# A change to a kernel

A Trainium2 kernel in raw Bass. Each change is traced through the code before it is run; then its result is given, and at the end why.

## The inputs

From the reference program:

~~~python
D_MODEL = 1024
BATCH = 1
SEQ = 256
DEPTH = 2
N_MIXERS = 2
N_DIFF = (DEPTH + 1) // 2
N_RET = DEPTH // 2
DA_HEADS = 8
DA_HEAD_DIM = 64
DA_V_DIM = 2 * DA_HEAD_DIM
Q_BLOCK = 128
RET_HEADS = 4
RET_DK = 256
RET_DV = 512
RET_CHUNK = 128
N_EXPERTS = 64
TOP_K = 8
N_GROUPS = 8
TOPK_GROUPS = 4
EXPERT_FF = 256
SHARED_FF = 256
ROUTED_SCALE = 2.5
DISPATCH_BLOCK = 128
EPS = 1e-6
kernel_name = "hybrid_diffattn_retnet_moe_adaln"
_drawn_inputs = setup_inputs
def setup_inputs(seed: int = 0) -> dict:
    key = jax.random.key(seed)
    ks = jax.random.split(key, 25)
    D, F, SF, E = D_MODEL, EXPERT_FF, SHARED_FF, N_EXPERTS
    nrm = lambda k, shape, s: jax.random.normal(k, shape, jnp.float32) * s
    gain = lambda k, shape: 1.0 + 0.02 * jax.random.normal(k, shape, jnp.float32)
    ret_in = 2 * RET_HEADS * RET_DK + 2 * RET_HEADS * RET_DV
    return {
        "x": nrm(ks[0], (BATCH, SEQ, D), 1.0),
        "c": nrm(ks[1], (BATCH, D), 1.0),
        "norm_mix": gain(ks[2], (DEPTH, D)),
        "norm_ffn": gain(ks[3], (DEPTH, D)),
        "ada_w": nrm(ks[4], (DEPTH, D, 6 * D), 0.5 * D ** -0.5),
        "ada_b": nrm(ks[5], (DEPTH, 6 * D), 0.02),
        "da_w_in": nrm(ks[6], (N_DIFF, D, 6 * DA_HEADS * DA_HEAD_DIM), D ** -0.5),
        "da_w_out": nrm(ks[7], (N_DIFF, DA_HEADS * DA_V_DIM, D), (DA_HEADS * DA_V_DIM) ** -0.5),
        "da_lq1": nrm(ks[8], (N_DIFF, DA_HEAD_DIM), 0.1),
        "da_lk1": nrm(ks[9], (N_DIFF, DA_HEAD_DIM), 0.1),
        "da_lq2": nrm(ks[10], (N_DIFF, DA_HEAD_DIM), 0.1),
        "da_lk2": nrm(ks[11], (N_DIFF, DA_HEAD_DIM), 0.1),
        "da_subln": gain(ks[12], (N_DIFF, DA_V_DIM)),
        "ret_w_in": nrm(ks[13], (N_RET, D, ret_in), D ** -0.5),
        "ret_w_out": nrm(ks[14], (N_RET, RET_HEADS * RET_DV, D), (RET_HEADS * RET_DV) ** -0.5),
        "ret_gn": gain(ks[15], (N_RET, RET_HEADS * RET_DV)),
        "router_w": nrm(ks[16], (DEPTH, D, E), D ** -0.5),
        "router_b": nrm(ks[17], (DEPTH, E), 0.01),
        "exp_w1": nrm(ks[18], (DEPTH, E, D, F), D ** -0.5),
        "exp_w3": nrm(ks[19], (DEPTH, E, D, F), D ** -0.5),
        "exp_w2": nrm(ks[20], (DEPTH, E, F, D), F ** -0.5),
        "sh_w1": nrm(ks[21], (DEPTH, D, SF), D ** -0.5),
        "sh_w3": nrm(ks[22], (DEPTH, D, SF), D ** -0.5),
        "sh_w2": nrm(ks[23], (DEPTH, SF, D), SF ** -0.5),
        "final_norm": gain(ks[24], (D,)),
    }
def setup_inputs(seed=0):
    import zlib
    import numpy as np
    out = dict(_drawn_inputs(seed))
    spreads = {}
    factors = {'da_lk1': 4.382, 'da_lq2': 4.776, 'ret_gn': 6.727, 'final_norm': 2.847}
    for name, (base, spread) in spreads.items():
        noise = np.random.default_rng([zlib.crc32(name.encode()), seed]).standard_normal(out[name].shape)
        drawn = base * np.exp(spread * noise) if base else spread * noise
        out[name] = __import__('jax').numpy.asarray(drawn.astype(out[name].dtype))
    for name, factor in factors.items():
        out[name] = (out[name] * factor).astype(out[name].dtype)
    return out
~~~

## The kernel

This version passes the check below. Parts that the changes do not touch are left out, as marked.

~~~python
import math
from contextlib import ExitStack
import concourse.bass as bass
from concourse import mybir
F32 = mybir.dt.float32
BF16 = mybir.dt.bfloat16
F32R = mybir.dt.float32r
I32 = mybir.dt.int32
ALU = mybir.AluOpType
ACT = mybir.ActivationFunctionType
AX_X = mybir.AxisListType.X
P = 128
# ... lines 13 to 15 left out
SLOTS = 64
# ... lines 17 to 24 left out
MIX0 = [kind * 4 + part for part in range(4) for kind in range(3)]
# ... lines 26 to 42 left out
def trunk(nc, x, c, norm_mix, norm_ffn, ada_w, ada_b, da_w_in, da_w_out, da_lq1, da_lk1, da_lq2, da_lk2,
          da_subln, ret_w_in, ret_w_out, ret_gn, router_w, router_b, exp_w1, exp_w3, exp_w2,
          sh_w1, sh_w3, sh_w2, final_norm, out):
    _, T, D = x.shape
    TC, KD = T // P, D // P
# ... lines 48 to 51 left out
    NH = D // 512
# ... lines 53 to 59 left out
    with ExitStack() as ctx:
# ... lines 61 to 69 left out
        X = sb("X", [P, TC, D])
# ... lines 71 to 77 left out
        arena, arena_r = sb2("arena", 12288)
        ident = sb("ident", [P, P])
        upper = sb("upper", [P, P], BF16)
        ones = sb("ones", [P, P], BF16)
        ident16 = sb("ident16", [P, P], BF16)
# ... lines 83 to 89 left out
        before = sb("before", [P, GROUPS, GROUPS])
# ... lines 91 to 108 left out
        banks = [ctx.enter_context(nc.psum_tensor(f"bank{i}", [P, 512], F32)) for i in range(8)]
        mod_dram = nc.dram_tensor("mod_dram", [DEPTH, 6, D], F32, kind="Internal").ap()
# ... lines 111 to 143 left out
        first_high = (mods_r[:, 3 * D:5 * D], HH_r[:, 0:2 * D], arena_r[:, 10240:12288])
        def high_of(key):
            kind, l, i = key
            return first_high[i] if (kind, l) == ("mix_in", 1) and i < 3 else high[kind, l][i % 2]
        rw_hi = arena_r[:, 8192:9216].rearrange("p (k m) -> p k m", k=KD)
        rw_lo = arena_r[:, 9216:10240].rearrange("p (k m) -> p k m", k=KD)
        da_junk = mods[:, 5 * D + 256:5 * D + 512].rearrange("p (b d) -> p b d", b=2)
        ret_junk = mods[:, 5 * D:5 * D + 256].bitcast(BF16)
        parts = arena[:, 0:3072].bitcast(BF16).rearrange("p (c r d) -> p c r d", c=TC, r=3)
        xg = arena[:, 8832:9856].rearrange("p (k n) -> p k n", k=KD)
        y = arena_r[:, 3072:5120].rearrange("p (r d) -> p r d", r=2)
        S = arena_r[:, 5120:5376]
        Pg = arena[:, 5376:5504].bitcast(BF16).rearrange("p (c n) -> p c n", c=TC)
        sg = arena[:, 5760:6272]
        eh = arena[:, 6272:6528].rearrange("p (b n) -> p b n", b=2)
        ehT = arena[:, 6528:6784].rearrange("p (b n) -> p b n", b=2)
        marks = arena[:, 10210:10212]
        wparts = arena[:, 9888:10080].bitcast(BF16).rearrange("p (e c r) -> p c e r", c=TC, r=3)
        wparts_of = arena[:, 9888:10080].bitcast(BF16)
        wsel = arena[:, 5680:5686].bitcast(BF16).rearrange("p (j c r) -> p c j r", c=TC, r=3)
        wsel_of = arena[:, 5680:5686].bitcast(BF16)
        keys = arena[0:E, 5504:5568]
        above = arena[0:E, 5568:5632]
        at_rank = arena[0:E, 5632:5664].bitcast(BF16)
        key_own = arena[0:E, 5664:5665]
        rank_own = arena[0:E, 5665:5666]
        count_own = arena[0:E, 5666:5667].bitcast(BF16)
        expert_at = arena[0:1, 5504:5568].bitcast(I32)
        limits = arena[0:1, 7808:8032].rearrange("a (i y m) -> a i y m", y=2, m=7)
        limits_row = arena[0:1, 7808:8032].rearrange("a (q m) -> a q m", m=7)
        over = arena[0:1, 7552:7776].rearrange("a (q m) -> a q m", m=7)
        wrest = arena[:, 7808:7936].rearrange("p (c e) -> p c e", c=TC)
        scoreT = arena[:, 6784:7040]
        w_slot = arena[:, 10208:10209]
# ... lines 178 to 219 left out
        scored, s_ready, exp_done, a_ready, a_turned, aT_ready, pv_done, o_ready = (
            sem(n) for n in ("scored", "s_ready", "exp_done", "a_ready", "a_turned", "aT_ready", "pv_done", "o_ready"))
        o_meansq, o_root, o_normed, o_turned, oT_unused = (
            sem(n) for n in ("o_meansq", "o_root", "o_normed", "o_turned", "oT_ready"))
        o_sumsq = sem("o_sumsq")
        lam_sums, lam_exp = sem("lam_sums"), sem("lam_exp")
        decay_arg, decay_exp, decay_ready = sem("decay_arg"), sem("decay_exp"), sem("decay_ready")
        out_done, first_rows_out, x_new = sem("out_done"), sem("first_rows_out"), sem("x_new")
        part_hi, rest_ready, part_mid, parts_ready = (sem(n) for n in ("part_hi", "rest_ready", "part_mid", "parts_ready"))
        scoresT_ready, weights_ready = sem("scoresT_ready"), sem("weights_ready")
        logits_done, scores_ready, chosen_ready, ranks_done, route_ready = (
            sem(n) for n in ("logits_done", "scores_ready", "chosen_ready", "ranks_done", "route_ready"))
# ... lines 232 to 238 stand in the diff
        routed_done = sem("routed_done")
        dve_step = sem("dve_step")
        written = sem("written")
        def tile_src(key):
            kind, l, i = key
            if kind == "ada":
                s, q = i // 4, i % 4
                return ada_w[l].rearrange("(p k) n -> p k n", k=KD)[:, 2 * q:2 * q + 2, s * D:(s + 1) * D]
            if kind == "mix_in":
                w, at = (da_w_in[0], MIX0[i]) if l == 0 else (ret_w_in[0], i)
                return w.rearrange("(p k) n -> p k n", k=KD)[:, :, at * 256:(at + 1) * 256]
            if kind == "mix_out":
# ... lines 251 to 270 left out
        proj0_bank = {i: banks[7 * (n % 2)] for n, (kind, i) in enumerate(turns) if kind == "proj"}
        proj1_bank = {i: banks[3 + ((i + 3) % 4 if i < 16 else (i + 1) % 2)] for i in range(24)}
        ada_bank = {k: banks[7 * (n % 2)] for n, (kind, k) in enumerate(turns) if kind == "ada"}
# ... lines 274 to 289 left out
        def _(sp):
# ... lines 291 to 307 left out
            def pair_used(l, t, q):
                if t == 0:
                    passes_of(l, q)
                if t in (0, 4):
                    sp.wait_ge(U[l]["up_done" if t == 0 else "down1"], sp.snap(units[l], min_val=1, max_val=255))
# ... lines 313 to 362 left out
        def _(pool):
# ... lines 364 to 377 left out
            step(nc.gpsimd.memset(ident[:, :], 0.0))
            step(nc.gpsimd.affine_select(out=ident[:, :], in_=ident[:, :], compare_op=ALU.not_equal, fill=1.0, base=0,
# ... lines 380 to 384 left out
            nc.gpsimd.tensor_copy(ident16[:, :], ident[:, :])
# ... lines 386 to 395 left out
            for first, last, rank0 in BIG_RANKS:
                nc.gpsimd.iota(rank_at[:, first:last, 0:2], pattern=[[2, last - first], [1, 2]], base=rank0, channel_multiplier=0,
# ... lines 398 to 465 left out
            for l in range(DEPTH):
# ... lines 467 to 476 left out
                if l == 1:
                    pool.wait_ge(x_new, 6)
                    pool.dma_start(gains[:, 4, :], final_norm.rearrange("(a d) -> a d", a=1).broadcast_to([P, D])
                                   ).then_inc(last_gain, 16)
                pool.wait_ge(route_ready, l + 1)
                unit = pool.alloc_register(f"pool_unit{l}")
                pool.reg_mov(unit, 0)
                with pool.Fori(0, STEPS) as it:
                    for kind in range(2):
                        n = pool.value_load(npass[0:1, bass.ds(it * 2 + kind, 1)], min_val=1, max_val=(4, 8)[kind])
                        pair = [pool.value_load(expert_at[0:1, bass.ds(it * 4 + 2 * kind + j, 1)], min_val=0, max_val=E - 1)
                                for j in range(2)]
                        with pool.Fori(0, n) as i:
                            g = pool.snap(unit, min_val=0, max_val=254)
                            pool.wait_ge(u["S_turned"], g + 1)
                            for j in range(2):
                                ins = nc.gpsimd.tensor_tensor(
                                    rk[:, TC * j:TC * j + TC], rank.rearrange("p e c -> p (e c)")[:, bass.ds(pair[j] * TC, TC)],
                                    pass_base.rearrange("p a b -> p (a b)")[:, bass.ds(i * TC + 4 * TC * kind, TC)], ALU.add)
                            ins.then_inc(u["cols_ready"], 1)
                            pool.wait_ge(weights_ready, l + 1)
                            for j in range(2):
                                nc.gpsimd.tensor_copy(wsel_of[:, 6 * j:6 * j + 6], wparts_of[:, bass.ds(pair[j] * 6, 6)])
                            pool.wait_ge(u["cols_ready"], g + 1)
                            pool.reg_add(unit, unit, 1)
                            for j in range(2):
                                for tc in range(TC):
                                    m = TC * j + tc
                                    if kind == 0:
                                        ins = nc.gpsimd.tensor_scalar(Pg[:, tc, SLOTS * j:SLOTS * (j + 1)], slot_no[:, :],
                                                                      rk[:, m:m + 1], None, ALU.is_equal)
                                    else:
                                        ins = nc.gpsimd.tensor_scalar(
                                            Pg[:, tc, :].rearrange("p (b j s) -> p j b s", b=2, j=2)[:, j],
                                            slot_no[:, 0:SLOTS // 2].unsqueeze(1).to_broadcast([P, 2, SLOTS // 2]),
                                            rk[:, m:m + 1], None, ALU.is_equal)
                            ins.then_inc(u["onehot_ready"], 1)
                if l == 0:
                    pool.wait_ge(routed_done, 2)
# ... lines 516 to 529 left out
        def _(act):
# ... lines 531 to 537 left out
            def load_root_table():
                nc.scalar.activation(lexp[:, 0:1], ident[:, 0:1], ACT.Sqrt)
# ... lines 540 to 555 left out
            def evict_hT():
# ... lines 557 to 566 left out
                def round_high(m):
# ... lines 568 to 571 left out
                    nc.scalar.copy(hT_hi[:, 2 * m:2 * m + 2, :], hT_full[:, 2 * m:2 * m + 2, :]).then_inc(hT_rounded, 1)
# ... lines 573 to 581 left out
            def round_w(*key):
                if key in split:
                    arrived(act, where[key])
                    nc.scalar.copy(high_of(key), slot(where[key])).then_inc(w_hi, 1)
# ... lines 586 to 594 left out
            def evict_proj(dst, func=None):
# ... lines 596 to 598 left out
                if func is None:
                    nc.scalar.copy(dst, src).then_inc(proj_out, 1)
# ... lines 601 to 608 left out
            def round_rw(l):
                act.wait_ge(late_consts_in, 16 * 5)
                act.wait_ge(rows_stored, 192)
                nc.scalar.copy(rw_hi, rw[:, :, :]).then_inc(rw_rounded, 1)
            def moe(l):
                norm_stats()
                round_w("shared", l, 1)
                nc.scalar.activation(lexp[:, 0:1], ident[:, 0:1], ACT.Sigmoid)
                release_ada(7 if l == 0 else 9)
                evict_hT()
                def part_high(tc):
                    nc.scalar.copy(parts[:, tc, 0, :], h[:, tc, :]).then_inc(part_hi, 1)
# ... lines 621 to 624 left out
                nc.scalar.activation(lexp[:, 0:1], ident[:, 0:1], ACT.Silu)
                act.wait_ge(sh_up, l + 1)
                nc.scalar.activation(sg, banks[0][:, :], ACT.Silu).then_inc(sh_silu, 1)
                release(2)
                for tc in range(TC):
                    act.wait_ge(rest_ready, TC * l + tc + 1)
                    nc.scalar.copy(parts[:, tc, 1, :], h[:, tc, :]).then_inc(part_mid, 1)
# ... lines 632 to 635 left out
                unit = act.alloc_register(f"act_unit{l}")
                act.reg_mov(unit, 0)
                with act.Fori(0, STEPS) as it:
                    for kind in range(2):
                        n = act.value_load(npass[0:1, bass.ds(it * 2 + kind, 1)], min_val=1, max_val=(4, 8)[kind])
                        F = (256, P)[kind]
                        with act.Fori(0, n):
                            g = act.snap(unit, min_val=0, max_val=254)
                            act.wait_ge(u["gathered"], g * 2 + 1)
                            for k in range(4):
                                to, got = xg[:, k, :], banks[2][:, P * k:P * k + P]
                                if kind == 1:
                                    to = to.rearrange("p (b n) -> p b n", b=2)
# ... lines 649 to 661 stand in the diff
                            act.reg_add(unit, unit, 1)
            def evict_aT(n):
                act.wait_ge(a_turned, n + 1)
                W = P * (1 + n % 2)
                nc.scalar.copy(da_aT[:, n % 2, 0:1 + n % 2, :], banks[5 + n % 2][:, 0:W].rearrange("p (b q) -> p b q", q=P)
                               ).then_inc(aT_ready, 1)
            def square_o(n):
                act.wait_ge(o_ready, n + 1)
                if n >= 2:
                    act.wait_ge(o_sumsq, n - 1)
                nc.scalar.activation(da_junk[:, n % 2, :], da_o[:, n % 2, n // 2, :], ACT.Square,
                                     accum_out=ss[:, DA_HEADS * (n % 2) + n // 2:DA_HEADS * (n % 2) + n // 2 + 1]
                                     ).then_inc(o_sumsq, 1)
# ... lines 675 to 685 left out
            def exps(n):
                W = P * (1 + n % 2)
# ... lines 688 to 728 left out
            def round_oT(m):
                act.wait_ge(oT_full, m + 1)
                nc.scalar.copy(da_oT[:, 512 * m:512 * m + 512], oT_full_at[0][:, 512 * m:512 * m + 512]).then_inc(oT_hi, 1)
# ... lines 732 to 768 left out
            nc.scalar.copy(raw2_1, ada_bank[8][:, 0:256]).then_inc(bank_rows_read, 1)
# ... lines 770 to 783 left out
            def keep_head(hd):
                for qb in range(TC):
# ... lines 786 to 790 left out
                    nc.scalar.copy(ret_o[:, qb, hd, :], banks[5 + qb][:, :]).then_inc(o_ready, 1)
            def round_yT(hd):
                act.wait_ge(oT_full, 4 + 4 * (hd + 1))
                nc.scalar.copy(ret_yT[:, :, hd, :], oT_full_at[1][:, 1024 * hd:1024 * hd + 1024].rearrange("p (c d) -> p c d", c=2)
# ... lines 795 to 833 left out
        def _(pe):
# ... lines 835 to 846 left out
            def turn_h():
                for tc in range(TC):
                    pe.wait_ge(h_ready, TC * norms[0] + tc + 1)
                    for m in range(4):
                        for kk in range(2):
                            ins = nc.tensor.transpose(
                                banks[m][:, T * kk + P * tc:T * kk + P * tc + P],
                                h[:, tc, P * (2 * m + kk):P * (2 * m + kk + 1)], ident[:, :])
# ... lines 855 to 860 left out
            def product(out, a, b, first, last):
                for i, (x1, x2) in enumerate(((0, 0), (0, 1), (1, 0))):
                    ins = nc.tensor.matmul(out, a[x1], b[x2], start=(first and i == 0), stop=(last and i == 2),
                                           skip_group_check=True)
# ... lines 865 to 888 left out
            def mix_out(l, i, tiles, src):
# ... lines 890 to 896 left out
                for b, tc in blocks:
                    for hf in range(NH):
                        ins = product(banks[4 + NH * tc + hf][:, :], src(2 * i + b, tc),
                                      [w[:, b, 512 * hf:512 * hf + 512] for w in ws], i == 0 and b == 0,
# ... lines 901 to 909 left out
            def moe(l):
# ... lines 911 to 920 left out
                for i in range(2):
                    if i == 0:
                        pe.wait_ge(scoresT_ready, l + 1)
                        for tc in range(TC):
                            ins = nc.tensor.transpose(banks[2][:, T + P * tc:T + P * tc + P], scoreT[:, P * tc:P * tc + P],
                                                      ident[:, :])
# ... lines 927 to 946 left out
                                             ).then_inc(experts_placed, 1)
                        for k in range(KD):
                            ins = product(banks[i][:, 256 * b:256 * b + 256], [w[:, k, b, :] for w in ws],
                                          [x[:, k, :] for x in hTs], k == 0, k == KD - 1)
                ins.then_inc(sh_up, 1)
                pe.wait_ge(sh_ready, l + 1)
                arrived(pe, where["shared", l, 2])
                w = tile_out(where["shared", l, 2])
                for tc in range(TC):
                    for hf in range(NH):
                        for b in range(2):
                            ins = nc.tensor.matmul(banks[4 + NH * tc + hf][:, :], shT[:, b, P * tc:P * tc + P],
                                                   w[:, b, 512 * hf:512 * hf + 512], start=(b == 0), stop=False,
# ... lines 960 to 971 stand in the diff
                unit = pe.alloc_register(f"pe_unit{l}")
                pe.reg_mov(unit, 0)
                def step_of(it, nth):
                    for kind in range(2):
                        p = 2 * nth + kind
                        t0 = MOE0[l] + 6 * (p - p // 3)
                        if p % 3 < 2:
                            w13 = [ring[(t0 + 2 * j) % RING // 2][:, :] for j in range(2)]
                            w2 = [slot(t0 + 4 + j) for j in range(2)]
                        else:
                            w13, w2 = third_w13, third[4:6]
                        w13 = [w.rearrange("p (w k n) -> p k w n", w=2, k=KD) for w in w13]
                        w2 = [w.rearrange("p (b n) -> p b n", b=2) for w in w2]
                        lanes = [(0, 0), (0, 1)] if kind == 0 else [(0, 0), (0, 1), (1, 0), (1, 1)]
                        W = P // len(lanes)
# ... lines 987 to 990 left out
                                pe.wait_ge(third_in[t], it * 32 + 16 * (10 * l + p // 3 + 1))
                        n = pe.value_load(npass[0:1, bass.ds(it * 6 + p, 1)], min_val=1, max_val=(4, 8)[kind])
                        with pe.Fori(0, n):
                            g = pe.snap(unit, min_val=0, max_val=254)
                            pe.wait_ge(u["onehot_ready"], g + 1)
                            for half in range(2):
                                if half == 1:
                                    pe.wait_ge(u["bank0_read"], g + 1)
                                for kk in range(4):
                                    for tc in range(TC):
                                        for r in range(3):
                                            ins = nc.tensor.matmul(
                                                banks[2 - 2 * half][:, P * kk:P * kk + 2 * W],
                                                parts[:, tc, r, P * (4 * half + kk):P * (4 * half + kk + 1)],
                                                Pg[:, tc, 0:2 * W], start=(tc == 0 and r == 0), stop=(tc == TC - 1 and r == 2))
# ... lines 1006 to 1021 stand in the diff
                                        arrived_now(2 * j + 1)
                                    if kind == 0:
                                        ins = nc.tensor.matmul(banks[1][W * i:W * i + W, :], xg[:, k, W * i:W * i + W],
                                                               w13[j][:, k, :, :], start=(k == 0), stop=(k == KD - 1))
                                    else:
                                        ins = nc.tensor.matmul(banks[1][W * i:W * i + W, 0:256], xg[:, k, W * i:W * i + W],
# ... lines 1028 to 1043 stand in the diff
                                            ins = nc.tensor.matmul(banks[hf][W * j:W * j + W, :], ehT[:, b, W * j:W * j + W],
                                                                   w2[j][:, b, 512 * hf:512 * hf + 512], start=(b == 0), stop=(b == 1))
                                else:
                                    for i, (b, j) in enumerate(lanes):
                                        if hf == 0 and b == 0:
                                            arrived_now(4 + j)
                                        ins = nc.tensor.matmul(banks[hf][W * i:W * i + W, :], ehT[:, 0, W * i:W * i + W],
                                                               w2[j][:, b, 512 * hf:512 * hf + 512], start=True, stop=True,
                                                               tile_position=(0, W * i))
                                ins.then_inc(u["down0" if hf == 0 else "down1"], 1)
                            pe.reg_add(unit, unit, 1)
                with pe.Fori(0, STEPS // 3) as it:
                    for r in range(3):
                        step_of(it, r)
                step_of(STEPS // 3, 0)
                total = pe.snap(unit, min_val=PAIRS, max_val=255)
# ... lines 1060 to 1067 stand in the diff
            turn_h()
            ada(0, 1, banks[4][:, 256:512])
            pe.wait_ge(row0_ready, 2)
            for s in range(2):
                for k in range(KD):
                    for q in range(4):
                        ins = nc.tensor.matmul(banks[5][32 * q:32 * q + 32, KD * s + k:KD * s + k + 1],
                                               mrow0[:, s, k:256:KD], ident[:, 32 * q:32 * q + 1], start=True, stop=True)
            ins.then_inc(rows0_turned, 1)
            def bank_read(n):
                if n >= 0:
                    kind, i = turns[n]
                    pe.wait_ge(proj_out if kind == "proj" else bank_rows_read, i + 1)
# ... lines 1081 to 1100 left out
            def turn_a(n):
# ... lines 1102 to 1104 left out
                for kb in range(1 + n % 2):
                    ins = nc.tensor.transpose(banks[5 + n % 2][:, P * kb:P * kb + P], da_a[:, n % 2, P * kb:P * kb + P], ident[:, :])
# ... lines 1107 to 1156 left out
            def turn_o(m):
                for hh in range(2):
                    for tc in range(TC):
                        ins = nc.tensor.transpose(oT_bank[m][:, T * hh + P * tc:T * hh + P * tc + P], da_o[:, tc, 2 * m + hh, :],
                                                  ident[:, :])
# ... lines 1162 to 1216 left out
            def ret_turn(hd):
                for half in range(2):
# ... lines 1219 to 1221 left out
                    for j in range(2):
                        d = P * (2 * half + j)
                        for tc in range(TC):
                            ins = nc.tensor.transpose(yT_bank[n][:, T * j + P * tc:T * j + P * tc + P],
                                                      ret_o[:, tc, hd, d:d + P], ident[:, :])
# ... lines 1227 to 1262 left out
        def _(dve):
# ... lines 1264 to 1272 left out
            def norm_root(last=False):
                n = norms[0]
                for tc in range(TC):
                    dve.wait_ge(root, TC * n + tc + 1)
                    step(nc.vector.reciprocal(rs[:, tc:tc + 1], rs[:, tc:tc + 1]))
                    if last:
                        nc.vector.scalar_tensor_tensor(out=h[:, tc, :], in0=X[:, tc, :], scalar=rs[:, tc:tc + 1],
                                                       in1=gains[:, 4, :], op0=ALU.mult, op1=ALU.mult).then_inc(h_ready, 1)
                    else:
                        nc.vector.tensor_scalar(h[:, tc, :].rearrange("t (k p) -> t k p", k=KD),
                                                X[:, tc, :].rearrange("t (p k) -> t k p", k=KD), rs[:, tc:tc + 1], None, ALU.mult
# ... lines 1284 to 1289 left out
            def evict_hT():
                n = norms[0] - 1
                def evict(m):
                    dve.wait_ge(h_turned, 4 * n + m + 1)
                    for kk in range(2):
                        k = 2 * m + kk
                        ins = nc.vector.tensor_scalar(hT_full[:, k, :], banks[m][:, T * kk:T * kk + T],
                                                      mod_T[:, n // 2, 3 * (n % 2) + 1, k:k + 1],
                                                      mod_T[:, n // 2, 3 * (n % 2), k:k + 1], ALU.mult, ALU.add)
# ... lines 1299 to 1312 left out
            def update_x(gate, done):
                for tc in range(TC):
                    dve.wait_ge(*done[tc])
                    for hf in range(NH):
                        ins = nc.vector.tensor_tensor(h[:, tc, 512 * hf:512 * hf + 512], banks[4 + NH * tc + hf][:, :],
                                                      gains[:, gate, 512 * hf:512 * hf + 512], ALU.mult)
# ... lines 1319 to 1323 left out
            def moe(l):
# ... lines 1325 to 1348 left out
                for tc in range(TC):
                    ins = nc.vector.tensor_tensor(cmp2[:, tc, :, :], cmp2[:, tc, :, :], before[:, :, :], ALU.mult)
# ... lines 1351 to 1353 left out
                step(nc.vector.tensor_scalar(grank, grank, TOPG - 0.5, -FAR, ALU.is_gt, ALU.mult))
# ... lines 1355 to 1366 left out
                dve.wait_ge(ranks_done, l + 1)
                nc.vector.scalar_tensor_tensor(out=choice, in0=banks[3][:, 0:TC * E].rearrange("p (c e) -> p c e", c=TC),
                                               scalar=1.0, in1=chosen, op0=ALU.add, op1=ALU.mult)
                nc.vector.scalar_tensor_tensor(out=key_own, in0=banks[3][0:E, 3 * E:3 * E + 1], scalar=float(E), in1=key_col[:, :],
                                               op0=ALU.mult, op1=ALU.add)
                nc.vector.tensor_copy(count_own[:, 0:1], banks[3][0:E, 3 * E:3 * E + 1])
                step(nc.vector.scalar_tensor_tensor(out=keys, in0=banks[3][0:E, 2 * E:3 * E], scalar=float(E), in1=key_row[:, :],
                                                    op0=ALU.mult, op1=ALU.add))
                step(nc.vector.tensor_scalar(above, keys, key_own, None, ALU.is_gt))
                step(nc.vector.tensor_reduce(rank_own, above, AX_X, ALU.add))
                nc.vector.tensor_scalar(at_rank, rank_at.rearrange("e i m -> e (i m)"), rank_own, None, ALU.is_equal
                                        ).then_inc(at_rank_ready, 1)
                nc.vector.tensor_scalar(rank.rearrange("p e c -> p c e"), choice, -1.0, None, ALU.add)
                u = U[l]
                nc.vector.memset(S.bitcast(F32), 0.0).then_inc(u["S_ready"], 1)
                nc.vector.memset(w_slot, 0.0).then_inc(u["S_turned"], 1)
                nc.vector.memset(marks[:, 0:1], 0.0).then_inc(u["bank0_read"], 1)
                nc.vector.memset(marks[:, 1:2], 0.0).then_inc(u["bank1_read"], 1)
                step(nc.vector.tensor_tensor(masked, score, chosen, ALU.mult))
                step(nc.vector.tensor_reduce(wsum, masked, AX_X, ALU.add))
                step(nc.vector.reciprocal(winv, wsum))
                for tc in range(TC):
                    ins = nc.vector.tensor_scalar(weight[:, tc, :], masked[:, tc, :], winv[:, tc:tc + 1], ROUTED_SCALE,
                                                  ALU.mult, ALU.mult)
                step(ins)
                dve.wait_ge(experts_placed, l + 1)
                nc.vector.tensor_copy(expert_at, banks[3][0:1, 4 * E:5 * E])
                step(nc.vector.tensor_copy(count_at, banks[3][0:1, 5 * E:6 * E]))
                pairs = count_at.rearrange("a (q j) -> a j q", j=2)
                step(nc.vector.tensor_tensor(cmax, pairs[:, 0, :], pairs[:, 1, :], ALU.max))
                dve.wait_ge(limits_ready, l + 1)
                step(nc.vector.tensor_tensor(over, cmax.unsqueeze(2).to_broadcast([1, PAIRS, 7]), limits_row, ALU.is_gt))
# ... lines 1399 to 1403 left out
                nc.vector.tensor_tensor(shT, sg.rearrange("p (b t) -> p b t", b=2),
                                        banks[1][:, :].rearrange("p (b t) -> p b t", b=2), ALU.mult).then_inc(sh_ready, 1)
# ... lines 1406 to 1412 left out
                unit = dve.alloc_register(f"dve_unit{l}")
                dve.reg_mov(unit, 0)
                with dve.Fori(0, STEPS) as it:
                    for kind in range(2):
                        n = dve.value_load(npass[0:1, bass.ds(it * 2 + kind, 1)], min_val=1, max_val=(4, 8)[kind])
                        F, W = (256, P)[kind], (SLOTS, SLOTS // 2)[kind]
                        with dve.Fori(0, n):
                            g = dve.snap(unit, min_val=0, max_val=254)
                            dve.wait_ge(u["gathered"], g * 2 + 2)
                            for k in range(4, KD):
                                to, got = xg[:, k, :], banks[0][:, P * (k - 4):P * (k - 4) + P]
                                if kind == 1:
                                    to = to.rearrange("p (b n) -> p b n", b=2)
# ... lines 1426 to 1434 stand in the diff
                                                              AX_X, ALU.add)
# ... lines 1436 to 1450 stand in the diff
                                dve.wait_ge(u["y_hi"], g * 2 + hf + 1)
                                nc.vector.tensor_tensor(y[:, 1, 512 * hf:512 * hf + 512], banks[hf][:, :],
                                                        y[:, 0, 512 * hf:512 * hf + 512], ALU.subtract
                                                        ).then_inc(u[f"bank{hf}_read"], 1)
                            dve.reg_add(unit, unit, 1)
                dve.wait_ge(gates_in, (32, 48)[l])
                update_x(5, ((routed_done, 2 * l + 1), (routed_done, 2 * l + 2)))
            norm_root()
            dve.wait_ge(rows0_in, 16 * 8)
            dve.wait_ge(ada_done, 2)
            step(nc.vector.tensor_tensor(mrow0[:, 1, :], banks[4][:, 256:512], brow0[:, 1, :], ALU.add))
            nc.vector.scalar_tensor_tensor(out=mrow0[:, 1, :], in0=mrow0[:, 1, :], scalar=1.0, in1=nrow0[:, 0, :],
                                           op0=ALU.add, op1=ALU.mult).then_inc(row0_ready, 1)
# ... lines 1464 to 1468 left out
            def later_rows(k):
# ... lines 1470 to 1483 left out
                if sec % 3 == 1:
                    gain = nrowA[:, 0, :] if l == 0 else nrowB[:, sec // 3, :]
                    nc.vector.scalar_tensor_tensor(out=row, in0=row, scalar=1.0, in1=gain,
                                                   op0=ALU.add, op1=ALU.mult).then_inc(rows_ready, 1)
# ... lines 1488 to 1491 left out
            step(nc.vector.tensor_tensor(lprod, lvec[:, 0:4:2, :], lvec[:, 1:4:2, :], ALU.mult))
            nc.vector.tensor_reduce(lsum[:, :], lprod, AX_X, ALU.add).then_inc(lam_sums, 1)
            nc.vector.tensor_scalar(subs[:, :], subg[:, :], 1.0 - LAM_INIT, None, ALU.mult)
# ... lines 1495 to 1497 left out
            def finish_a(n):
                W = P * (1 + n % 2)
                dve.wait_ge(exp_done, 2 * n + 2)
                step(nc.vector.reciprocal(soft[:, 2, n, :], soft[:, 1, n, :]))
                step(nc.vector.tensor_tensor(soft[:, 2, n, 1:2], soft[:, 2, n, 1:2], nlam[:, :], ALU.mult))
                if n >= 2:
                    dve.wait_ge(a_turned, n - 1)
                step(nc.vector.tensor_scalar(da_a[:, n % 2, 0:W], da_s[:, n % 2, 0, 0:W], soft[:, 2, n, 0:1], None, ALU.mult))
                nc.vector.scalar_tensor_tensor(out=da_a[:, n % 2, 0:W], in0=da_s[:, n % 2, 1, 0:W], scalar=soft[:, 2, n, 1:2],
                                               in1=da_a[:, n % 2, 0:W], op0=ALU.mult, op1=ALU.add).then_inc(a_ready, 1)
# ... lines 1508 to 1510 left out
            def mask_scores(n):
                hd, qb = n // 2, n % 2
                W = P * (1 + qb)
# ... lines 1514 to 1518 left out
                for m in range(2):
                    ins = nc.vector.scalar_tensor_tensor(out=sn[:, m, :], in0=dist[:, T - W:T], scalar=-8.0 * slope,
                                                         in1=banks[1 + 2 * (n % 2) + m][:, 0:W], op0=ALU.mult, op1=ALU.add)
                step(ins)
                step(nc.vector.tensor_reduce(soft[:, 0, n, :], sn, AX_X, ALU.max))
                nc.vector.tensor_scalar(soft[:, 0, n, :], soft[:, 0, n, :], -0.125, None, ALU.mult).then_inc(s_ready, 1)
# ... lines 1525 to 1554 left out
            def mean_squares(some, items):
                dve.wait_ge(o_sumsq, items)
                nc.vector.tensor_scalar(some(ss), some(ss), 1.0 / P, EPS, ALU.mult, ALU.add).then_inc(o_meansq, 1)
            def normalize_o(some, heads, nth):
                dve.wait_ge(o_root, nth)
                step(nc.vector.reciprocal(some(rs), some(rs)))
                for tc in range(TC):
                    o = da_o[:, tc, heads, :]
                    ins = nc.vector.tensor_tensor(o, o, some(rs)[:, tc, :].unsqueeze(2).to_broadcast([P, o.shape[1], P]), ALU.mult)
# ... lines 1564 to 1597 left out
            def mask_ret(hd):
# ... lines 1599 to 1601 left out
                nc.vector.scalar_tensor_tensor(out=ret_s[:, 0:T], in0=banks[0][:, 0:T], scalar=RET_DK ** -0.5,
                                               in1=decay[:, hd, :], op0=ALU.mult, op1=ALU.mult)
                nc.vector.scalar_tensor_tensor(out=ret_s[:, T:T + P], in0=banks[0][:, T:T + P], scalar=RET_DK ** -0.5,
                                               in1=decay[:, hd, 0:P], op0=ALU.mult, op1=ALU.mult).then_inc(s_ready, 1)
            def gated_yT(hd):
                dve.wait_ge(proj_out, 28 + 2 * hd + 2)
                for ch in range(4 * hd, 4 * hd + 4):
                    dve.wait_ge(o_turned, 4 + ch // 2 + 1)
                    nc.vector.scalar_tensor_tensor(out=oT_full_at[1][:, T * ch:T * ch + T],
                                                   in0=yT_bank[ch // 2][:, T * (ch % 2):T * (ch % 2) + T],
                                                   scalar=gn[:, ch:ch + 1], in1=ret_sg[:, ch, :], op0=ALU.mult, op1=ALU.mult
# ... lines 1613 to 1628 left out
            nc.vector.tensor_scalar(ss[:, 0:8], ss[:, 0:8], 1.0 / 512, EPS, ALU.mult, ALU.add).then_inc(o_meansq, 1)
# ... lines 1630 to 1632 left out
            for n in range(2 * RET_HEADS):
                ins = nc.vector.tensor_scalar(ret_o[:, n % 2, n // 2, :], ret_o[:, n % 2, n // 2, :], rs[:, n:n + 1], None, ALU.mult)
# ... lines 1635 to 1657 left out
            norm_root(last=True)
# ... lines 1659 to 1662 left out
def kernel(**inputs):
# ... lines 1664 to 1669 left out
    for name in _INS:
        a = _np.ascontiguousarray(inputs[name])
        arrays[f"in_{name}_dram"] = a
        args.append(nc.dram_tensor(f"in_{name}_dram", a.shape, _mybir.dt.from_np(a.dtype), kind="ExternalInput").ap())
    for i, (shape, dtype) in enumerate(_OUTS):
        dt = _mybir.dt.from_np(_np.dtype(dtype))
        args.append(nc.dram_tensor(f"out_{i}_dram", shape, dt, kind="ExternalOutput").ap())
# ... lines 1677 to 1680 left out
~~~

## The check

Each version is built for the chip and then run in the instruction-level simulator with its race detector on. The run must end, and the outputs must be finite and agree with the reference within bounds. A version can fail by a data race, a semaphore race, a deadlock, NaN or inf, wrong values, a read of memory that it has not written, or a refusal by the build. The simulator fills memory that was never written with NaN and refuses most reads of bytes that still belong to an earlier tile.

## Change 1, to the kernel above

~~~diff
--- before.py
+++ after.py
@@ -232,7 +232,7 @@
         at_rank_ready, experts_placed, limits_ready = (sem(n) for n in ("at_rank_ready", "experts_placed", "limits_ready"))
         sh_up, sh_silu, sh_ready, sh_down = (sem(n) for n in ("sh_up", "sh_silu", "sh_ready", "sh_down"))
         U = [{n: sem(f"{n}{l}") for n in (
-            "cols_ready", "onehot_ready", "gathered", "xg_lo", "xg_hi", "S_turned", "w_ready", "up_done", "silu_done",
+            "cols_ready", "onehot_ready", "gathered", "xg_lo", "xg_hi", "w_turned", "S_turned", "w_ready", "up_done", "silu_done",
             "eh_ready", "eh_turned", "ehT_ready", "combined", "S_ready", "down0", "down1", "y_hi", "bank0_read",
             "bank1_read")}
             for l in range(DEPTH)]
@@ -649,13 +649,12 @@
                                     got = banks[2][:, P * k:P * k + SLOTS].unsqueeze(1).to_broadcast([P, 2, SLOTS])
                                 ins = nc.scalar.activation(to, got, ACT.Identity,
                                                            scale=mod_T[:, l, 4, k:k + 1], bias=mod_T[:, l, 3, k:k + 1])
-                                if k % 2:
-                                    ins.then_inc(u["xg_lo"], 1)
+                                ins.then_inc(u["xg_lo"], 1)
                             act.wait_ge(u["up_done"], g + 1)
                             nc.scalar.activation(sg[:, 0:F], banks[1][:, 0:F], ACT.Silu).then_inc(u["silu_done"], 1)
-                            act.wait_ge(u["eh_turned"], g + 1)
-                            nc.scalar.copy(ehT[:, 0:F // P, :], banks[2][:, 0:F].rearrange("p (b n) -> p b n", n=P)
-                                           ).then_inc(u["ehT_ready"], 1)
+                            for b in range(2 - kind):
+                                act.wait_ge(u["eh_turned"], g * 2 + 1 + kind + b)
+                                nc.scalar.copy(ehT[:, b, :], banks[2 - b][:, 0:P]).then_inc(u["ehT_ready"], 1 + kind)
                             for hf in range(NH):
                                 act.wait_ge(u[f"down{hf}"], g + 1)
                                 nc.scalar.copy(y[:, 0, 512 * hf:512 * hf + 512], banks[hf][:, :]).then_inc(u["y_hi"], 1)
@@ -960,12 +959,11 @@
                                                    skip_group_check=True)
                 ins.then_inc(sh_down, 1)
                 u = U[l]
-                def combine(tc, last=False):
-                    for hf in range(NH):
-                        for r in range(2):
-                            ins = nc.tensor.matmul(banks[4 + NH * tc + hf][:, :], S[:, P * tc:P * tc + P],
-                                                   y[:, r, 512 * hf:512 * hf + 512], start=False, stop=(last and r == 1),
-                                                   skip_group_check=True)
+                def combine(tc, hf, last=False):
+                    for r in range(2):
+                        ins = nc.tensor.matmul(banks[4 + NH * tc + hf][:, :], S[:, P * tc:P * tc + P],
+                                               y[:, r, 512 * hf:512 * hf + 512], start=False, stop=(last and r == 1),
+                                               skip_group_check=True)
                     return ins
                 pe.wait_ge(parts_ready, l + 1)
                 pe.wait_ge(route_ready, l + 1)
@@ -1006,16 +1004,22 @@
                                 ins.then_inc(u["gathered"], 1)
                             pe.wait_ge(u["S_ready"], g + 1)
                             for tc in range(TC):
-                                nc.tensor.matmul(banks[3][:, P * tc:P * tc + P], Pg[:, tc, :], ident16[:, :],
-                                                 start=True, stop=True)
-                            for tc in range(TC):
                                 ins = nc.tensor.matmul(banks[3][:, T:T + 6], Pg[:, tc, :], wsel[:, tc, :, :],
                                                        start=(tc == 0), stop=(tc == TC - 1))
-                            ins.then_inc(u["S_turned"], 1)
+                            ins.then_inc(u["w_turned"], 1)
+                            def turn_S():
+                                for tc in range(TC):
+                                    ins = nc.tensor.matmul(banks[3][:, P * tc:P * tc + P], Pg[:, tc, :], ident16[:, :],
+                                                           start=True, stop=True)
+                                ins.then_inc(u["S_turned"], 1)
+                            def turn_eh(b):
+                                pe.wait_ge(u["eh_ready"], g * 2 + 1 + kind + b)
+                                nc.tensor.transpose(banks[2 - b][:, 0:P], eh[:, b, :], ident[:, :]).then_inc(u["eh_turned"], 1 + kind)
+                            if kind == 1:
+                                turn_S()
                             pe.wait_ge(u["bank1_read"], g + 1)
                             for k in range(KD):
-                                if k % 2 == 0:
-                                    pe.wait_ge(u["xg_lo" if k < 4 else "xg_hi"], g * 2 + k // 2 % 2 + 1)
+                                pe.wait_ge(u["xg_lo" if k < 4 else "xg_hi"], g * 4 + k % 4 + 1)
                                 for i, (b, j) in enumerate(lanes):
                                     if k == 0 and b == 0:
                                         arrived_now(2 * j)
@@ -1028,16 +1032,23 @@
                                                                w13[j].rearrange("p k w (n b) -> p k b w n", b=2)[:, k, b],
                                                                start=(k == 0), stop=(k == KD - 1), tile_position=(0, W * i))
                             ins.then_inc(u["up_done"], 1)
-                            combine(0)
-                            pe.wait_ge(u["eh_ready"], g + 1)
-                            for b in range(2 - kind):
-                                ins = nc.tensor.transpose(banks[2][:, P * b:P * b + P], eh[:, b, :], ident[:, :])
-                            ins.then_inc(u["eh_turned"], 1)
-                            combine(1).then_inc(u["combined"], 1)
-                            pe.wait_ge(u["ehT_ready"], g + 1)
+                            if kind == 0:
+                                pe.wait_ge(u["w_ready"], g + 1)
+                                turn_S()
+                            combine(0, 0)
+                            combine(0, 1)
+                            turn_eh(0)
+                            combine(1, 0)
+                            if kind == 0:
+                                turn_eh(1)
+                            combine(1, 1).then_inc(u["combined"], 1)
+                            if kind == 1:
+                                pe.wait_ge(u["ehT_ready"], g * 2 + 2)
                             for hf in range(NH):
                                 if kind == 0:
                                     for b in range(2):
+                                        if hf == 0:
+                                            pe.wait_ge(u["ehT_ready"], g * 2 + 1 + b)
                                         for j in range(2):
                                             if hf == 0 and b == 0:
                                                 arrived_now(4 + j)
@@ -1060,8 +1071,9 @@
                 pe.wait_ge(u["S_ready"], total + 1)
                 pe.wait_ge(u["bank0_read"], total + 1)
                 pe.wait_ge(u["bank1_read"], total + 1)
-                combine(0, last=True).then_inc(routed_done, 1)
-                combine(1, last=True).then_inc(routed_done, 1)
+                for tc in range(TC):
+                    combine(tc, 0, last=True)
+                    combine(tc, 1, last=True).then_inc(routed_done, 1)
             pe.wait_ge(cb_ready, 1)
             ada(0, 0, banks[4][:, 0:256])
             pe.wait_ge(pool_consts, 1)
@@ -1426,9 +1438,8 @@
                                     got = banks[0][:, P * (k - 4):P * (k - 4) + SLOTS].unsqueeze(1).to_broadcast([P, 2, SLOTS])
                                 ins = nc.vector.tensor_scalar(to, got, mod_T[:, l, 4, k:k + 1], mod_T[:, l, 3, k:k + 1],
                                                               ALU.mult, ALU.add)
-                                if k % 2:
-                                    ins.then_inc(u["xg_hi"], 1)
-                            dve.wait_ge(u["S_turned"], g + 2)
+                                ins.then_inc(u["xg_hi"], 1)
+                            dve.wait_ge(u["w_turned"], g + 1)
                             for i in range(P // W):
                                 j = i % 2
                                 ins = nc.vector.tensor_reduce(w_slot[W * i:W * i + W, :], banks[3][W * i:W * i + W, T + 3 * j:T + 3 * j + 3],
@@ -1436,15 +1447,10 @@
                             ins.then_inc(u["w_ready"], 1)
                             dve.wait_ge(u["w_ready"], g + 1)
                             dve.wait_ge(u["silu_done"], g + 1)
-                            if kind == 0:
-                                ins = nc.vector.scalar_tensor_tensor(out=eh.rearrange("p b n -> p n b"),
-                                                                     in0=banks[1][:, F:2 * F].rearrange("p (n b) -> p n b", b=2),
-                                                                     scalar=w_slot, in1=sg[:, 0:F].rearrange("p (n b) -> p n b", b=2),
-                                                                     op0=ALU.mult, op1=ALU.mult)
-                            else:
-                                ins = nc.vector.scalar_tensor_tensor(out=eh[:, 0, :], in0=banks[1][:, F:2 * F], scalar=w_slot,
-                                                                     in1=sg[:, 0:F], op0=ALU.mult, op1=ALU.mult)
-                            ins.then_inc(u["eh_ready"], 1)
+                            for b in range(2 - kind):
+                                nc.vector.scalar_tensor_tensor(out=eh[:, b, :], in0=banks[1][:, F + b:2 * F:2 - kind], scalar=w_slot,
+                                                               in1=sg[:, b:F:2 - kind], op0=ALU.mult, op1=ALU.mult
+                                                               ).then_inc(u["eh_ready"], 1 + kind)
                             dve.wait_ge(u["combined"], g + 1)
                             nc.vector.tensor_copy(S, banks[3][:, 0:T]).then_inc(u["S_ready"], 1)
                             for hf in range(NH):
~~~

### Trace

1. Hunks in order.
 - Semaphore list: `w_turned` is added per layer.
 - ACT: `xg_lo` rises per k. `ehT` is copied one b at a time from `banks[2 - b][:, 0:P]`, with `eh_turned` and `ehT_ready` rising 2 per pass.
 - PE: `combine` takes one hf.
 - PE: the weight matmuls into `banks[3][:, T:T + 6]` come first and raise `w_turned`. `turn_S` writes `banks[3][:, 0:T]`, early for kind 1 and late for kind 0. `xg` waits become per k.
 - PE: `combine` calls and `turn_eh` are interleaved; `ehT_ready` waits are per b.
 - PE tail: same combines, split.
 - DVE: `xg_hi` per k; the wait moves from `S_turned` to `w_turned`.
 - DVE: `eh` is one instruction per b, with `eh_ready` rising 2 per pass.

2. `xg_lo`/`xg_hi` counts. ACT raises `xg_lo` four times per pass, DVE raises `xg_hi` four times. PE waits `g * 4 + k % 4 + 1`: at g=0, k=0..3 give 1,2,3,4 and k=4..7 again 1..4 on `xg_hi`; at g=10, 41..44. The previous pass ends at 40, so each wait needs its own write. ACT and DVE queues are strict FIFO by the Trainium skill's PSUM page. Closed.

3. `eh_ready`, `eh_turned`, `ehT_ready` counts. Kind 0 raises by 1 twice and waits 2g+1, 2g+2. Kind 1 raises by `1 + kind` = 2 once and waits `g * 2 + 1 + kind + b` = 2g+2. With a kind-0 pass at g=0 and a kind-1 pass at g=1: 1, 2, then 4. ACT's kind-1 wait is also 2g+2, and PE's `ehT_ready` wait is `g * 2 + 2`. All agree. Is an increment of 2 on a compute instruction accepted? The skill's overview says compute semaphores increment by 1; whether the builder refuses 2 is not stated. It stays a small doubt.

4. `eh` slices. Kind 0, F=256: `banks[1][:, F + b:2 * F:2]` is columns 256+b, 258+b, ..., 128 elements; `sg[:, b:256:2]` also 128. The removed form put bank column 256+2n+b at `eh[p,b,n]`, the same element. Kind 1, F=128: columns 128:256 step 1 with `sg[:, 0:128:1]`. One PSUM tensor input and one SBUF input, output to SBUF: legal for VectorE. Closed.

5. Does the b=1 transpose overwrite `banks[1]` too early? Kind 0: PE waits `eh_ready` 2g+2, raised by the second `eh` instruction, the last reader of bank 1's up half. ACT's Silu read precedes it, because DVE waits `silu_done` g+1 first. ACT then copies bank 1 columns 0:128 and raises `ehT_ready` to 2g+2. PE waits that value at hf=0, b=1, before hf=1 writes `banks[1]`. The hf=0 products write bank 0 meanwhile, a different bank. Closed by `pe.wait_ge(u["ehT_ready"], g * 2 + 1 + b)`.

6. Bank 2 with b=0: ACT's `xg_lo` reads all completed before the up products finished. The transpose overlaps DVE's second `eh` product, which reads bank 1 only. The next pass's gather into bank 2 follows the `ehT_ready` wait. Closed.

7. Who guards `Pg`, `wsel` and `rk` now? Pool waits `S_turned` g+1; the DVE memset supplies the first 1, then `turn_S` one per pass. Gather and weight matmuls precede `turn_S` on PE, and matmuls complete in program order by the TensorE page. So `S_turned` covers all three readers in both kinds. Closed.

8. S copy. DVE no longer waits `S_turned` g+2 but reads `banks[3][:, 0:T]` after `combined` g+1. `combine(1, 1)` is issued after `turn_S` in both kinds, and PE matmuls end in order. `S` itself was last read by those combines. Closed.

9. Combines: `S_ready` g+1 and `bank1_read` g+1 are waited before the first one, and `bank0_read` g+1 before gather half 1, so both `y` halves are present. Banks 4..7 each still receive r=0 and r=1 with `start=False`. The tail raises `routed_done` after hf=1 of each tc, covering hf=0. Closed.

10. Bank 3 between the weight read and `turn_S`, kind 0. PE raises `w_turned`; DVE reduces `banks[3][..., T + 3 * j:T + 3 * j + 3]` twice and raises `w_ready`. PE executes `pe.wait_ge(u["w_ready"], g + 1)` and only then `turn_S()`. Ordered.

11. The same place, kind 1. `ins.then_inc(u["w_turned"], 1)` sits on the weight matmul; then `if kind == 1: turn_S()` issues two matmuls into `banks[3][:, 0:P]` and `[:, P:2P]` with no wait. DVE passes `dve.wait_ge(u["w_turned"], g + 1)` and performs P//W = 4 reductions from `banks[3]` columns 256..261. Does anything order the two? PE's next waits, `bank1_read` and `xg_lo`, come after `turn_S`. DVE waits neither `S_turned` nor anything else raised after `turn_S` until `combined`. Nothing does. The bytes differ, columns 0..255 against 256..261, but the bank and the partition quadrants are the same. The PSUM page says a TensorE write and a VectorE read of one bank and quadrant at once is an error even for disjoint columns. The removed wait `S_turned, g + 2` had covered both.

12. Can step 11 overlap in time? DVE reaches the wait after four `tensor_scalar` instructions on `banks[0]` that start at `gathered` 2g+2. PE by then has `S_ready` g+1 already met, since DVE raised it in the preceding pass, so four short matmuls usually finish first. Overlap is therefore unlikely by timing, yet no semaphore forbids it. A detector that judges by order sees it on the first kind-1 pass, g=1 if the first pair takes one pass; one that judges by simulated time may not.

13. Deadlock. Kind 0 `turn_S` needs `w_ready`, which needs `w_turned` and `gathered`, both raised earlier. `turn_eh` needs `silu_done` after `up_done`, raised earlier. DVE's `combined` wait needs the pass's transposes, whose `eh` products DVE issued before it. ACT's `eh_turned` waits precede its `down` waits, matching PE order. No cycle.

14. Weighing. Most of the change closes, the riskiest reuse being `banks[1]`, closed in step 5. The one unordered pair is kind 1's `turn_S` write against the weight reductions on bank 3, which kind 0 guards explicitly. It exists on every kind-1 pass, though overlap depends on timing. The increment of 2 is a lesser doubt. The expected first failure is a PSUM bank conflict reported as a data race, with a considerable chance of passing if only actual overlap is flagged.

Verdict before the run: it fails with a data race (chance of passing: 42 in 100).

### Result

The version failed with a data race.

~~~text
PsumBankConflict: PSUM bank conflict (core 0): DVE READ(bank3) and the earlier PE WRITE(bank3) both use PSUM bank 3, partitions 0-31, and nothing orders them: the earlier instruction is PE instruction #1461 and engine DVE is only synchronized with PE instructions through #1459.
Prior Instruction I-4238 :  PE Matmult out=[dt.float32@bank3_set+128:[[512, 128], [1, 128]]] in=[dt.bfloat16@ident16_set:[[128, 128], [1, 128]], dt.bfloat16@arena_set+10880:[[24576, 128], [1, 128]]] start_tensor_calc=True stop_tensor_calc=True tile_size=(128, 128) tile_position=(0, 0)  update:S[S_turned0]++1
Current Instruction I-9019 : DVE TensorReduce wait:S[w_turned0]>=R[DVE_tmp_9016] out=[dt.float32@arena_set+10208:[[12288, 32], [1, 1]]] in=[dt.float32@bank3_set+256:[[512, 32], [1, 3]]] op=AluOpType.add axis=AxisListType.X 
~~~

## Trying a fix

Step 11 found this: #1461 is the tc=1 matmul of kind 1's early `turn_S`, `w_turned0` covers only #1459, and the reader is the first 32-row reduction. One repair is `w_ready` before `turn_S`; kind 0's later place has it and delays no up product.

~~~diff
--- before.py
+++ after.py
@@ -1016,6 +1016,4 @@
                                 pe.wait_ge(u["eh_ready"], g * 2 + 1 + kind + b)
                                 nc.tensor.transpose(banks[2 - b][:, 0:P], eh[:, b, :], ident[:, :]).then_inc(u["eh_turned"], 1 + kind)
-                            if kind == 1:
-                                turn_S()
                             pe.wait_ge(u["bank1_read"], g + 1)
                             for k in range(KD):
@@ -1033,7 +1031,6 @@
                                                                start=(k == 0), stop=(k == KD - 1), tile_position=(0, W * i))
                             ins.then_inc(u["up_done"], 1)
-                            if kind == 0:
-                                pe.wait_ge(u["w_ready"], g + 1)
-                                turn_S()
+                            pe.wait_ge(u["w_ready"], g + 1)
+                            turn_S()
                             combine(0, 0)
                             combine(0, 1)
~~~

All four kind-1 reductions now end before `turn_S` writes bank 3, and `combined` still follows it, so the copy into `S` is covered. `w_ready` needs only `gathered`, `w_turned` and earlier DVE work, so no cycle arises. Pool gets `S_turned` later but still once per pass, after the last read of `Pg`. The remaining risk is a second conflict that the first one hid, in the split `eh` path or in the counts; the trace closes these, so passing is likely. Chance of passing: 85 in 100.

The patched version passed the check.

The run confirms that `w_ready` before `turn_S()` closes the conflict and exposes no second fault; the patched version was not run on a chip. The patch cures the fault. It gives up kind 1's early `turn_S()`. The wait alone, before the early call, would also order the pair but stand ahead of the up products. "covers only #1459" is too narrow: the message says "through #1459".

## Why change 1 failed

The rule is the message's and the PSUM page's: PE writes and VectorE reads of one bank and quadrant must be ordered, even on disjoint columns. Before the change, DVE's wait, `S_turned` at `g + 2`, came after all four bank 3 matmuls. The change made DVE wait for `w_turned` instead, which kind 1 raises before its two `turn_S` matmuls.

By the PSUM page a real overlap on a chip raises `PSUM_COLLISION` and mostly gives the reader wrong data; whether timing gives one is not run.

The trace in hindsight. The forecast before the run was right, and step 11 decided it. One phrase of step 11 is false: "nor anything else raised after `turn_S` until `combined`". `silu_done` comes first: ACT raises it after `up_done`, which PE raises after `turn_S`. It still comes after the four reductions, so the finding stands. Step 12's "Overlap is therefore unlikely by timing" is a guess; the check judged by order. The first run settles how the check judges, not how likely an overlap is on a chip. The runs also settle step 3's doubt: the build accepted increments of 2, and the patched version leaves them in place.

To carry over. When a semaphore increment is moved earlier so that a reader of a PSUM bank can start sooner, check for every loop variant that each TensorE write to the same bank and quadrants, even on other columns, is ordered either to end before the reader starts or to start after the reader ends. If producers are then reordered, recheck which semaphore still guards their SBUF inputs.
